# A change to a kernel

A Trainium2 kernel in raw Bass. Each change is traced through the code before it is run; then its result is given, and at the end why.

## The inputs

From the reference program:

~~~python
D_MODEL = 2048
BATCH = 1
SEQ = 256
DEPTH = 1
HEAD_DIM = 128
N_HEADS = D_MODEL // HEAD_DIM
N_HEADS_SB = N_HEADS // 2
N_HEADS_DIL = N_HEADS - N_HEADS_SB
D_SB = N_HEADS_SB * HEAD_DIM
D_DIL = N_HEADS_DIL * HEAD_DIM
QKV_WIDTH = 3 * (D_SB + D_DIL)
DILATED_BRANCHES = ((128, 1), (512, 4), (2048, 16))
QUERY_BLOCK = 128
D_FF = 5504
CONV_WIDTH = 3
ROPE_THETA = 10000.0
RMS_EPS = 1e-6
MIX_WIDTH = D_MODEL
LRU_WIDTH = MIX_WIDTH // 2
GMLP_WIDTH = MIX_WIDTH - LRU_WIDTH
IN_WIDTH = 2 * LRU_WIDTH + 2 * GMLP_WIDTH
LRU_HEADS = 8
LRU_HEAD_DIM = LRU_WIDTH // LRU_HEADS
CONV_WIDTH_2 = 4
CONV_LEFT = 2
LRU_C = 8.0
GMLP_HEADS = 8
GMLP_HEAD_DIM = GMLP_WIDTH // GMLP_HEADS
CHUNK = 128
PEER_HEADS = 8
PEER_KEYS = 128
PEER_EXPERTS = PEER_KEYS * PEER_KEYS
PEER_TOPK = 16
PEER_QDIM = 256
PEER_HALF = PEER_QDIM // 2
PEER_BLOCK = 128
EPS = 1e-6
_drawn_inputs = setup_inputs
def setup_inputs(seed=0):
    out = dict(first_inputs(seed))
    for name, value in second_inputs(seed + 1).items():
        if name != "x":
            out[name + "_2"] = value
    return out
def setup_inputs(seed=0):
    import zlib
    import numpy as np
    out = dict(_drawn_inputs(seed))
    spreads = {}
    factors = {'mix_norm_g_2': 3.428,
     'lru_b_a_2': 32.302,
     'lru_b_x_2': 8.0,
     'gmlp_ln_g_2': 35.243,
     'gmlp_ln_b_2': 38.586,
     'ffn_norm_g_2': 30.168,
     'final_norm_g_2': 8.019,
     'conv_b_2': 2.908,
     'gmlp_b_s_2': 3.747}
    for name, (base, spread) in spreads.items():
        noise = np.random.default_rng([zlib.crc32(name.encode()), seed]).standard_normal(out[name].shape)
        drawn = base * np.exp(spread * noise) if base else spread * noise
        out[name] = __import__('jax').numpy.asarray(drawn.astype(out[name].dtype))
    for name, factor in factors.items():
        out[name] = (out[name] * factor).astype(out[name].dtype)
    return out
~~~

## The kernel

This version passes the check below. Parts that the changes do not touch are left out, as marked.

~~~python
import concourse.bass as bass
from concourse import mybir
import numpy as np
F32 = mybir.dt.float32
F32R = mybir.dt.float32r
U32 = mybir.dt.uint32
F16 = mybir.dt.float16
ALU = mybir.AluOpType
ACT = mybir.ActivationFunctionType
# ... lines 10 to 16 stand in the diff
NF = FF // 128
EPS = 1e-6
# ... lines 19 to 22 left out
NR, NQ, LA = 3, 8, 4
RANGES = [(0, 43), (43, 86), (86, 128)]
NI = 43
# ... lines 26 to 38 left out
P_U, P_VV = [], []
# ... lines 40 to 46 left out
def on_pool(u):
    g = 2 * u
    if P_IN <= g < P_WO2:
# ... lines 50 to 68 stand in the diff
    return slice(fb * 512, (fb + 1) * 512)
class Mat:
    def __init__(self, at, name, kb, n=KC):
        self.h = at(name + "h", kb, [128, n, T], F32R)
        self.l = at(name + "l", kb + n, [128, n, T], F32R)
def build(nc, A, out):
    sems = {}
    def S(name):
        if name not in sems:
            sems[name] = nc.alloc_semaphore("s_" + name)
        return sems[name]
    def at(name, kb, shape, dt=F32):
        return nc.alloc_sbuf_tensor_at(name, shape, dt, offset=BASE + int(kb * KB))
    RA, RB, RC = 78, 110, 142
    x = at("x", 0, [128, 2, D])
    raw = [at(f"raw{i}", 16 + 8 * i, [128, 4, 512]) for i in range(NR)]
    hiR = at("hiR", 40, [128, NQ, 512], F32R)
    loR = at("loR", 56, [128, NQ, 512], F32R)
    ident = at("ident", 72, [128, 128])
# ... lines 88 to 90 left out
    lv = at("lv", 74.625, [128, 96])
    lz = at("lz", 75.125, [128, 96])
# ... lines 93 to 99 stand in the diff
    QK = at("QK", RC + 16, [128, 4, 2, T])
    am_sb = at("am_sb", RC + 24, [128, 384])
# ... lines 102 to 133 left out
    lT = [at(f"lT{i}", RC + 48.5 + 9 * i, [128, 2, T]) for i in range(2)]
    lQ = [at(f"lQ{i}", RC + 50.5 + 9 * i, [128, 2, T]) for i in range(2)]
# ... lines 136 to 159 stand in the diff
    skT = at("skT", o + 8, [128, 16, 128])
    sc = [at(f"sc{i}", o + 16 + i, [128, 2, 128]) for i in range(2)]
# ... lines 162 to 165 left out
    ixu = at("ixu", o + 23.25, [128, 2, 2, 8, 16], U32)
    pos = at("pos", o + 25.25, [128, 2, 8, 16], U32)
    io16 = at("io16", o + 26.25, [128, 16])
    eq = at("eq", o + 26.375, [128, 128, 16])
# ... lines 170 to 177 stand in the diff
        tiles += [A[name][i] for i in range(n)]
    for a, b in RANGES:
        tiles += [A["u"][i] for i in range(a, b)] + [A["v"][i] for i in range(a, b)]
# ... lines 181 to 190 left out
    def split_hi(e, g):
# ... lines 192 to 196 left out
        if g >= NQ:
            e.wait_ge(S("piece"), g - NQ + 2)
        e.copy(hiR[:, r:r + 2, :], raw[n % NR][:, q:q + 2, :]).then_inc(S("hi"), 1)
    def split_lo(e, g, pool=False):
        if g >= NP or g % 2 or on_pool(g // 2) != pool:
            return
        n, r, q = g // 4, g % NQ, g % 4
        e.wait_ge(S("hi"), g // 2 + 1)
        e.tensor_tensor(loR[:, r:r + 2, :], raw[n % NR][:, q:q + 2, :], hiR[:, r:r + 2, :].bitcast(F32),
                        ALU.subtract).then_inc(S("lo_pool" if pool else "lo_dve"), 1)
    def wait_piece(e, g):
        if on_pool(g // 2):
# ... lines 209 to 223 stand in the diff
        hi, lo = hiR[:, g % NQ, :], loR[:, g % NQ, :]
        for tb in range(2):
# ... lines 226 to 229 left out
        m.then_inc(S("piece"), 1)
# ... lines 231 to 237 left out
    def dve_norm_scale(e, i, q):
        if q == 0:
            e.wait_ge(S(norm_load[i][0]), norm_load[i][1])
        for tb in range(2):
            e.scalar_tensor_tensor(norm_tmp[i][:, tb, quarter(q)], x[:, tb, quarter(q)], norm_rs[i][:, tb:tb + 1],
                                   norm_gain[i][:, quarter(q)], ALU.mult, ALU.mult).then_inc(S("ntmp"), 1)
    def pe_norm_turn(e, i, q):
        for tb in range(2):
# ... lines 246 to 254 left out
        for tb in range(2):
# ... lines 256 to 259 left out
        for tb in range(2):
# ... lines 261 to 271 left out
    def act_root(e, n, ss):
        e.activation(ss[:, 2:4], ss[:, 0:2], ACT.Sqrt, bias=eps, scale=1.0 / D).then_inc(S("sqrt"), 1)
# ... lines 274 to 277 left out
    def dve_sum_parts(e, n, col):
        e.reduce_sum(st[:, col + 8:col + 10], st[:, col:col + 8].rearrange("p (a b) -> p a b", a=2),
                     AX.X).then_inc(S("part"), 1)
# ... lines 281 to 286 left out
    def dve_out_evac(e, i, fb, end):
        cs = quarter(fb)
        if fb == 0:
            e.wait_ge(S(out_load[i][0]), out_load[i][1])
        e.wait_ge(S("piece"), end)
# ... lines 292 to 296 left out
    def act_out_square(e, i, fb, end):
        for tb in (1, 0):
# ... lines 299 to 303 left out
            e.activation(out_junk[i][:, tb, :], bank[out_banks[i][fb][tb]][:, :], ACT.Square,
                         accum_out=st[:, c:c + 1]).then_inc(S("fsq"), 1)
    def dve_branch(e, i):
# ... lines 307 to 311 left out
        for tb in range(2):
            for fb in range(4):
                cs = quarter(fb)
                e.scalar_tensor_tensor(x[:, tb, cs], out_fo[i][:, tb, cs], st[:, col + 12 + tb:col + 13 + tb],
                                       x[:, tb, cs], ALU.mult, ALU.add).then_inc(S("xb"), 1)
# ... lines 317 to 319 left out
    def act_branch(e, i):
        col = out_col[i]
        e.wait_ge(S("part"), 1 + 2 * i)
        act_root(e, 1 + 2 * i, st[:, col + 8:col + 14])
        for tb in range(2):
            for fb in range(4):
                e.wait_ge(S("xb"), 8 * i + 4 * tb + fb + 1)
                c = col + 16 + 4 * tb + fb
                e.activation(out_fo[i][:, tb, quarter(fb)], x[:, tb, quarter(fb)], ACT.Square,
                             accum_out=st[:, c:c + 1]).then_inc(S("xsq"), 1)
        e.wait_ge(S("part"), 2 + 2 * i)
# ... lines 331 to 402 left out
    def act_attention(e, s):
        j, left = divmod(s - 4, 4)
# ... lines 405 to 785 left out
        for tb in range(2):
# ... lines 787 to 807 left out
    def act_layer_norm(e, s):
        for tb in range(2):
            d = s - 2 * tb
            if d == 3:
                e.wait_ge(S("ln_c"), tb + 1)
                for i in range(2):
                    jk = (lR if i == 0 else lI)[tb][:, :, :].rearrange("p a t -> p (a t)")
                    e.activation(jk, gv[:, tb, quarter(i)], ACT.Square, accum_out=ln(tb, 4 + i)).then_inc(S("ln_sq"), 1)
# ... lines 816 to 818 left out
    def pool_layer_norm(e, s):
        for tb in range(2):
            if s - 2 * tb == 9:
# ... lines 822 to 824 left out
                e.tensor_tensor(gv[:, tb, :], gv[:, tb, :], lnb[:, :], ALU.add).then_inc(S("ln_out"), 1)
# ... lines 826 to 828 left out
    def pe_choice(e, s):
# ... lines 830 to 842 left out
        for n in range(2):
            if s - (DEC0 + DECP * n) == 13:
# ... lines 845 to 847 left out
                else:
                    e.wait_ge(S("sel"), 1)
# ... lines 850 to 852 left out
    def act_choice(e, s):
        c, d = divmod(s - 4, 4)
        if d == 0 and 0 <= c < 16:
            e.wait_ge(S("piece"), P_Q + 4 * c + 4)
            e.copy(qT[c][:, :], bank[c % 4][:, 0:T]).then_inc(S("qT"), 1)
        h, d = divmod(s - TK0, TKP)
        if d == 1 and 0 <= h < 8:
            for tb in range(2):
# ... lines 861 to 863 left out
                e.copy(sc[tb][:, :, :].rearrange("p a b -> p (a b)"), bank[4 + tb][:, 0:T]).then_inc(S("tk_cp"), 1)
        for n, tb in enumerate((1, 0)):
# ... lines 866 to 869 left out
            elif d == 14:
                e.wait_ge(S("d_tr"), n + 1)
                for i in range(2):
                    e.copy(selb[:, i, half(tb)], bank[4][:, i * 128:(i + 1) * 128]).then_inc(S("sel_ij"), 1)
                e.mul(selb[:, 2, half(tb)], bank[4][:, 256:384], 4096.0).then_inc(S("sel_g"), 1)
    def dve_choice(e, s):
        lo8, hi8 = slice(0, 8), slice(8, 16)
        chains = [(0, 0), (0, 1), (1, 0), (1, 1)]
        for h in range(8):
# ... lines 879 to 898 left out
            elif d == 7:
                for tb in range(2):
                    e.tensor_tensor(cand[tb][:, :, :], v16[tb][:, 0, :].unsqueeze(2).to_broadcast([128, 16, 16]),
                                    v16[tb][:, 1:2, :].to_broadcast([128, 16, 16]), ALU.add).then_inc(S("tk"), 1)
# ... lines 903 to 922 left out
        for n, tb in enumerate((1, 0)):
            d = s - (DEC0 + DECP * n)
            pa, pb, xi, xj, I_, J_, e1, g_ = fl
# ... lines 926 to 930 left out
            if d == 0:
# ... lines 932 to 938 stand in the diff
                e.wait_ge(S("dec"), 16 * n + 2)
                e.tensor_copy(pa[:, :], pu).then_inc(S("dec"), 1)
                e.wait_ge(S("dec"), 16 * n + 3)
                e.scalar_tensor_tensor(pb[:, :], pa[:, :], -16.0, pb[:, :], ALU.mult, ALU.add).then_inc(S("dec"), 1)
# ... lines 943 to 955 left out
            elif d in (3, 6):
                e.wait_ge(S("dec"), 16 * n + (7 if d == 3 else 11))
                e.reduce_sum((I_ if d == 3 else J_)[:, :], eq[:, :, :], AX.X).then_inc(S("dec"), 1)
            elif d == 7:
                e.tensor_tensor(v2(e1), bv, bv[:, :, 0:1].to_broadcast([128, 8, 16]), ALU.subtract).then_inc(S("dec"), 1)
            elif d == 9:
                e.wait_ge(S("d_exp"), n + 1)
                e.reduce_sum(sm, v2(e1), AX.X).then_inc(S("dec"), 1)
                e.wait_ge(S("dec"), 16 * n + 14)
                e.reciprocal(rc, sm).then_inc(S("dec"), 1)
# ... lines 966 to 986 stand in the diff
    def dve_gates(e, r, s):
        i0, i1 = RANGES[r]
        ni = i1 - i0
        for n in gate_at(r, s):
            k, v = NG * r + n, n % 2
            ts = slice(4 * n, 4 * n + 4)
            if k == 0:
                e.wait_ge(S("sel"), 2)
# ... lines 995 to 999 left out
            e.tensor_tensor(OI[v][:, :, 0:ni], selb[:, 0, ts].unsqueeze(2).to_broadcast([128, 4, ni]),
                            ioh[:, None, i0:i1].to_broadcast([128, 4, ni]), ALU.is_equal).then_inc(S("g_oi"), 1)
# ... lines 1002 to 1005 left out
    def pe_gates(e, r, s):
        ni = RANGES[r][1] - RANGES[r][0]
        for n in gate_at(r, s - 2):
            k, v, b = NG * r + n, n % 2, u_bank(r) + 2 + n % 2
            e.wait_ge(S("g_og"), k + 1)
            if n >= 2:
                e.wait_ge(S("g_ev"), k - 1)
# ... lines 1013 to 1017 left out
    def act_gates(e, r, s):
        ni = RANGES[r][1] - RANGES[r][0]
        for n in gate_at(r, s - 3):
            k, b = NG * r + n, u_bank(r) + 2 + n % 2
# ... lines 1022 to 1164 stand in the diff
            pe_norm_turn(e, 0, q)
        for fb in range(4):
# ... lines 1167 to 1181 left out
        for n, (fb, k) in enumerate(WO_ORDER):
# ... lines 1183 to 1207 left out
        for fb in range(4):
# ... lines 1209 to 1217 left out
        for fb in range(2):
# ... lines 1219 to 1234 left out
        for fb in range(4):
# ... lines 1236 to 1250 left out
        for c in range(16):
# ... lines 1252 to 1255 left out
            for q in range(4):
                if c == 0:
                    e.wait_ge(S("nlo"), 24 + 2 * q + 2)
                stationary(e, P_Q + 4 * c + q, q, XA, bank[c % 4][:, 0:T])
                pe_choice(e, 4 * c + q)
        for r, (i0, i1) in enumerate(RANGES):
# ... lines 1262 to 1290 stand in the diff
        e.activation(tmp0[:, 0, :], x[:, 0, :], ACT.Square, accum_out=ss[:, 0:1]).then_inc(S("x0sq"), 1)
        split_hi(e, 0)
# ... lines 1293 to 1312 left out
        for n in range(64):
            split_hi(e, P_WO + n + LA)
            act_attention(e, 128 + n)
            for fb, end in ((0, 30), (1, 31), (2, 47)):
                if n == end + 1:
# ... lines 1318 to 1320 left out
                    e.wait_ge(S("piece"), P_WO + end + 1)
                    act_out_square(e, 0, fb, P_WO + end + 1)
        e.wait_ge(S("piece"), P_UP)
# ... lines 1324 to 1331 left out
        for n in range(4 * NF):
            split_hi(e, P_DN + n + LA)
            act_ffn(e, 8 * NF + n)
            if n % NF == 0 and n:
                e.wait_ge(S("piece"), P_DN + n)
                act_out_square(e, 1, n // NF - 1, P_DN + n)
        e.wait_ge(S("piece"), P_GV)
# ... lines 1339 to 1358 left out
        e.wait_ge(S("part"), 5)
# ... lines 1360 to 1365 left out
        for r, (i0, i1) in enumerate(RANGES):
            n = 4 * (i1 - i0)
            for s in range(n):
# ... lines 1369 to 1392 stand in the diff
        pair = (2 * (fb % 2), 2 * (fb % 2) + 1)
        e.wait_ge(S("piece"), P_V + 16 * fb + 16)
        for tb in range(2):
            e.copy(vt[:, tb, quarter(fb)], bank[pair[tb]][:, :]).then_inc(S("vt"), 1)
    def act_gv(e, fb):
        e.wait_ge(S("piece"), P_GV + 16 * fb + 16)
        for tb in range(2):
            e.activation(gv[:, tb, quarter(fb)], bank[2 * fb + tb][:, :], ACT.Gelu_apprx_tanh).then_inc(S("gv"), 1)
    def act_x2_square(e, fb):
        for tb in range(2):
            e.wait_ge(S("x2"), 2 * fb + tb + 1)
            if fb:
# ... lines 1405 to 1418 stand in the diff
        e.memset(cst[:, 1:2], 1.0).then_inc(S("cst"), 1)
        e.wait_ge(S("x1"), 16)
        e.scalar_tensor_tensor(tmp0[:, 1, :], x[:, 1, :], 1.0, x[:, 1, :], ALU.mult, ALU.mult,
                               accum_out=ss[:, 1:2]).then_inc(S("x1sq"), 1)
# ... lines 1423 to 1483 left out
        for r, (i0, i1) in enumerate(RANGES):
            n = 4 * (i1 - i0)
            for s in range(n):
# ... lines 1487 to 1518 stand in the diff
        for tb in range(2):
            e.tensor_tensor(x[:, tb, quarter(fb)], x[:, tb, quarter(fb)], bank[2 * (fb % 2) + tb][:, :],
                            ALU.add).then_inc(S("x2"), 1)
    def dve_lambda(e, i):
# ... lines 1523 to 1529 left out
        if n == 0:
            e.tensor_scalar(z2, e_, 2.0, None, ALU.add).then_inc(S("lam"), 1)
# ... lines 1532 to 1537 left out
        elif n == 4:
            e.tensor_scalar(pl, z2, 1.0 / 17, 1.0 / 15, ALU.mult, ALU.add).then_inc(S("lam"), 1)
        elif 5 <= n < 19:
            if n % 2:
                e.tensor_tensor(pl, pl, z2, ALU.mult).then_inc(S("lam"), 1)
            else:
                e.tensor_scalar(pl, pl, 1.0 / (13 - (n - 6)), None, ALU.add).then_inc(S("lam"), 1)
# ... lines 1545 to 1548 left out
        elif n == 21:
            e.scalar_tensor_tensor(sp_, pl, 2.0, sp_, ALU.mult, ALU.add).then_inc(S("lam"), 1)
# ... lines 1551 to 1554 left out
    def pool_program(e):
# ... lines 1556 to 1566 left out
        for n in range(64):
            split_lo(e, P_WO2 + n + LA, True)
# ... lines 1569 to 1584 stand in the diff
        load(e, "x0", x[:, 0, :], A["x"][0])
        load(e, "x1", x[:, 1, :], A["x"][1])
        load(e, "gp", gp[:, :], A["g_pre_mix"].partition_broadcast(128))
# ... lines 1588 to 1593 left out
        for n in range(NR, NT):
# ... lines 1595 to 1604 left out
            elif n == P_DN // 4 + 4:
                e.wait_ge(S("piece"), P_DN)
                load(e, "ffn_const", g3[:, :], A["g_post_ffn"].partition_broadcast(128))
                load(e, "ffn_const", g4[:, :], A["g_mix2"].partition_broadcast(128))
            elif n == P_GV // 4 + 4:
                e.wait_ge(S("piece"), P_GV)
# ... lines 1611 to 1617 left out
            elif n == P_WO2 // 4 + 7:
                e.wait_ge(S("gm_lo"), 8)
                load(e, "peer_const", g5[:, :], A["g_ffn2"].partition_broadcast(128))
                load(e, "peer_const", skT[:, :, :], A["skT"])
                load(e, "peer_const", io16[:, :], A["iota"][0:16].partition_broadcast(128))
                load(e, "peer_const", ioh[:, :], A["iota_h"].partition_broadcast(128))
# ... lines 1624 to 1637 stand in the diff
                        e.wait_ge(S("gates"), 2 * p + i + 1)
                        load(e, f"lw{i}", lw[i][:, :, :], A["lw"][2 * p + 2 + i])
# ... lines 1640 to 1646 stand in the diff
    act_program(nc.scalar)
    dve_program(nc.vector)
    pool_program(nc.gpsimd)
def _constants():
# ... lines 1651 to 1659 left out
    for window, dil in ((128, 1), (512, 4), (2048, 16)):
        same = (qq - kk) % dil == 0
        dist = (qq - kk) // dil
# ... lines 1663 to 1668 stand in the diff
    cos, sin = np.cos(ang).T, np.sin(ang).T
    c["cosT"] = np.concatenate([cos, cos], 0)
    c["sinT"] = np.concatenate([-sin, sin], 0)
# ... lines 1672 to 1685 left out
def kernel(**inputs):
    import concourse.bacc as _bacc
    from concourse.bass_utils import run_bass_kernel_spmd as _run
    I = {n: np.asarray(a) for n, a in inputs.items()}
# ... lines 1690 to 1717 left out
    a["w_in2"] = _stat(np.concatenate(blocks, 1))
    a["w_out2"] = _mov(I["w_out_2"][0], [(fb, k) for fb in range(4) for k in WO2_ORDER])
    a["w_q"] = _stat(I["peer_w_q_2"][0])
# ... lines 1721 to 1729 stand in the diff
                       0).transpose(1, 2, 0, 3)
    c8 = lambda v: v.reshape(-1, 8, 128).transpose(2, 0, 1).reshape(128, -1)
    a["lv"] = np.concatenate([c8(I["conv_w_2"][0]), c8(I["conv_b_2"][0]), c8(I["lru_b_a_2"][0]),
# ... lines 1733 to 1744 left out
~~~

## The check

Each version is built for the chip and then run in the instruction-level simulator with its race detector on. The run must end, and the outputs must be finite and agree with the reference within bounds. A version can fail by a data race, a semaphore race, a deadlock, NaN or inf, wrong values, a read of memory that it has not written, or a refusal by the build. The simulator fills memory that was never written with NaN and refuses most reads of bytes that still belong to an earlier tile.

## Change 1, to the kernel above

~~~diff
--- before.py
+++ after.py
@@ -10,7 +10,7 @@
 AX = mybir.AxisListType
 D = 2048
 T = 256
-TS = 64
+TS = 32
 TD = T - TS
 KC = D // 128
 FF = 5504
@@ -50,19 +50,17 @@
         return u % 6 == 0
     if P_Q <= g < P_U[0]:
         return u % 3 == 0
-    for r, (a, b) in enumerate(RANGES):
-        if P_U[r] <= g < P_VV[r]:
-            return u % 2 == 0
-        if P_VV[r] <= g < P_VV[r] + 4 * (b - a):
-            return u % 3 == 0
     return False
 LO_COUNT, _n = [], {True: 0, False: 0}
 for _u in range(NP // 2):
     _n[on_pool(_u)] += 1
     LO_COUNT.append((_n[False], _n[True]))
-ROWS = TS
-SLOT = {90 + int(6.9 * k): k for k in range(2 * ROWS + 1)}
-LAST_SLOT = max(SLOT)
+ROWS = 128 * TS // 128
+NROW = 2 * ROWS
+PLACES = [P_U[r] + 4 + 10 * k for r in (1, 2) for k in range((16, 15)[r - 1])]
+PLACES += [P_VV[r] + NI + 3 + int(3.5 * k) for r in range(3) for k in range((36, 36, 26)[r])]
+SLOT = {p - P_U[0]: k for k, p in enumerate(sorted(PLACES))}
+assert len(SLOT) == 2 * NROW + 1
 def half(tb):
     return slice(tb * 128, (tb + 1) * 128)
 def quarter(fb):
@@ -93,7 +91,8 @@
     st = at("st", 75.5, [128, 256])
     eps, one = cst[:, 0:1], cst[:, 1:2]
     XA, XB = Mat(at, "XA", RA), Mat(at, "XB", RB)
-    bank = [nc.alloc_psum_tensor(f"ps{i}", [128, 512], F32) for i in range(8)]
+    ps = nc.alloc_psum_tensor("ps", [128, 8, 512], F32)
+    bank = [ps[:, i, :] for i in range(8)]
     gp = at("gp", RC, [128, D])
     tmp0 = at("tmpx", RB, [128, 2, D])
     vt = at("vt", RC, [128, 2, D])
@@ -136,24 +135,26 @@
     lX = [at(f"lX{i}", RC + 52.5 + 9 * i, [128, T]) for i in range(2)]
     gm = [at(f"gm{i}", RC + 62.5 + i, [128, T]) for i in range(2)]
     junk3 = at("junk3", RB + 28, [128, 2, 512])
-    ring = [at(f"ring{i}", 8 * i, [128, D]) for i in range(2)]
+    XAx = at("XAx", RA, [128, 2, KC, T], F32R)
+    ring = [at(f"ring{i}", 4 * i, [128, 1024]) for i in range(2)]
     SG = NI * TD / 256
-    S_, ah = at("S_", RB, [128, NI, TD]), at("ah", RB, [128, NI, TD], F32R)
-    G_, al = at("G_", RB + SG, [128, NI, TD]), at("al", RB + SG, [128, NI, TD], F32R)
+    S_, G_ = at("S_", RB, [128, NI, TD]), at("G_", RB + SG, [128, NI, TD])
+    hl = at("hl", RB, [128, 2, NI, TD], F32R)
+    ah, al = hl[:, 0, :, :], hl[:, 1, :, :]
     tmp3 = at("tmp4", RB, [128, 2, D])
     o = RB + 2 * SG
     OJ = [at(f"OJ{i}", o + i, [128, 4, 128], F16) for i in range(2)]
     OI = [at(f"OI{i}", o + 2 + 0.375 * i, [128, 4, NI], F16) for i in range(2)]
     OG = [at(f"OG{i}", o + 2.75 + 0.6875 * i, [128, 2, 4, NI], F16) for i in range(2)]
-    o = RB + 2 * SG + 6.25
+    o = RB + 2 * SG + 4.125
     selb = at("selb", o, [128, 4, T], F16)
     ioh = at("ioh", o + 2, [128, 128], F16)
     hrep, vsum = at("hrep", o + 2.25, [128, D]), at("vsum", o + 2.25, [128, D])
-    yT = at("yT", o + 10.25, [128, KC, TD])
-    idx = at("idx", o + 22.25, [128, ROWS], U32)
-    gs = at("gs", o + 22.5, [128, ROWS])
-    dots = at("dots", o + 22.75, [128, ROWS])
-    gated = at("gated", o + 23, [128, ROWS])
+    yT = [at("yT0", 8, [128, 8, TD]), at("yT1", o + 10.25, [128, 8, TD])]
+    idx = at("idx", 15, [128, ROWS, 2], U32)
+    gs = at("gs", 15.25, [128, ROWS])
+    dots = at("dots", 15.375, [128, ROWS, 2])
+    gated = at("gated", 15.625, [128, ROWS])
     o = RB + SG
     qT = [at(f"qT{i}", o - 16 + i, [128, T]) for i in range(16)]
     g5 = at("g5", o, [128, D])
@@ -170,8 +171,10 @@
     fl = [at(f"fl{i}", o + 34.375 + i / 2, [128, 128]) for i in range(8)]
     S_BUSY = int((SG - 16) * 256 / TD)
     xd = nc.dram_tensor("x_mid", [2, 128, D], F32)
+    xr = at("xr", RA, [128, 2, D])
     gf = at("gf", RA + 16, [128, D])
-    ot = at("ot", RA, [128, 2, D])
+    junk4 = at("junk4", RA + 24, [128, 3, 512])
+    sel4 = at("sel4", RA + 30, [128, 128])
     tiles = []
     for name, n in (("w_in_v", 16), ("w_in_qk", 32), ("w_out", 16), ("w_up", 86), ("w_down", 43), ("w_gv", 8),
                     ("w_in2", 24), ("w_out2", 16), ("w_q", 16)):
@@ -209,15 +212,25 @@
             e.wait_ge(S("lo_pool"), LO_COUNT[g // 2][1])
         else:
             e.wait_ge(S("lo_dve"), LO_COUNT[g // 2][0])
-    def stationary(e, g, q, X, dst, nt=T):
+    def experts_in(e, g, q, dst):
+        wait_piece(e, g)
+        hi, lo = hiR[:, g % NQ, :], loR[:, g % NQ, :]
+        both = dst[:, 0:2 * TD].rearrange("p (a t) -> p a t", a=2)
+        for j in range(4):
+            k = 4 * q + j
+            wh, wl = hi[:, j * 128:(j + 1) * 128], lo[:, j * 128:(j + 1) * 128]
+            e.matmul(both, wh, XAx[:, :, k, 0:TD], start=(k == 0), stop=False, skip_group_check=True)
+            m = e.matmul(dst[:, 0:TD], wl, XAx[:, 0, k, 0:TD], start=False, stop=(k == KC - 1), skip_group_check=True)
+        m.then_inc(S("piece"), 1)
+    def stationary(e, g, q, X, dst):
         wait_piece(e, g)
         hi, lo = hiR[:, g % NQ, :], loR[:, g % NQ, :]
         for j in range(4):
             k = 4 * q + j
             wh, wl = hi[:, j * 128:(j + 1) * 128], lo[:, j * 128:(j + 1) * 128]
-            e.matmul(dst, wh, X.h[:, k, 0:nt], start=(k == 0), stop=False)
-            e.matmul(dst, wh, X.l[:, k, 0:nt], start=False, stop=False)
-            m = e.matmul(dst, wl, X.h[:, k, 0:nt], start=False, stop=(k == KC - 1))
+            e.matmul(dst, wh, X.h[:, k, :], start=(k == 0), stop=False)
+            e.matmul(dst, wh, X.l[:, k, :], start=False, stop=False)
+            m = e.matmul(dst, wl, X.h[:, k, :], start=False, stop=(k == KC - 1))
         m.then_inc(S("piece"), 1)
     def moving(e, g, xh, xl, dsts, first, last):
         wait_piece(e, g)
@@ -932,7 +945,7 @@
                 e.wait_ge(S("tk"), 32 * 8)
                 if n:
                     e.wait_ge(S("sel"), 1)
-                    e.wait_ge(S("sp_ix"), 5)
+                    e.wait_ge(S("sp_ix"), 2 + 3 * (128 // TS))
                 e.tensor_copy(pb[:, :], pu).then_inc(S("dec"), 1)
                 e.wait_ge(S("dec"), 16 * n + 1)
                 e.tensor_scalar(pu, pu, 4, None, ALU.logical_shift_right).then_inc(S("dec"), 1)
@@ -966,21 +979,24 @@
                 e.wait_ge(S("dec"), 16 * n + 15)
                 e.tensor_tensor(v2(g_), v2(e1), rc.unsqueeze(2).to_broadcast([128, 8, 16]), ALU.mult).then_inc(S("dec"), 1)
             elif d == 10 and n == 0:
-                hi_, ids = slice(TD - 128, 128), xi
+                own, ids = slice(TD - 128, 128), xi
                 e.wait_ge(S("dec"), 16)
-                e.scalar_tensor_tensor(ids[hi_, :], I_[hi_, :], 128.0, J_[hi_, :], ALU.mult, ALU.add).then_inc(
+                e.scalar_tensor_tensor(ids[own, :], I_[own, :], 128.0, J_[own, :], ALU.mult, ALU.add).then_inc(
                     S("sp_ix"), 1)
                 e.wait_ge(S("sp_ix"), 1)
-                for j in range(2):
-                    ps, cs = slice(TS * j, TS * j + TS), slice(ROWS * j, ROWS * j + ROWS)
-                    e.tensor_copy(idx[ps, :], ids[hi_, cs]).then_inc(S("sp_ix"), 1)
-                    e.tensor_copy(gs[ps, :], g_[hi_, cs]).then_inc(S("sp_ix"), 1)
+                e.tensor_scalar(ids[own, :], ids[own, :], 2.0, None, ALU.mult).then_inc(S("sp_ix"), 1)
+                e.wait_ge(S("sp_ix"), 2)
+                for j in range(128 // TS):
+                    part, cs = slice(TS * j, TS * j + TS), slice(ROWS * j, ROWS * j + ROWS)
+                    e.tensor_copy(idx[part, :, 0], ids[own, cs]).then_inc(S("sp_ix"), 1)
+                    e.tensor_scalar(idx[part, :, 1], ids[own, cs], 1.0, None, ALU.add).then_inc(S("sp_ix"), 1)
+                    e.tensor_copy(gs[part, :], g_[own, cs]).then_inc(S("sp_ix"), 1)
             elif d == 14:
                 e.wait_ge(S("sel_g"), n + 1)
                 e.scalar_tensor_tensor(selb[:, 3, half(tb)], bank[4][:, 256:384], 4096.0, selb[:, 2, half(tb)],
                                        ALU.mult, ALU.subtract).then_inc(S("sel"), 1)
     GATE0 = [DEC0 + 2 * DECP + 2 - 4 * 16, 1, 1]
-    GATE_STEP = [2.3, 3.3, 3.2]
+    GATE_STEP = [2.0, 2.8, 2.7]
     NG = TD // 4
     def gate_at(r, s):
         return [n for n in range(NG) if GATE0[r] + int(GATE_STEP[r] * n) == s]
@@ -1022,143 +1038,174 @@
             e.wait_ge(S("g_mm"), k + 1)
             e.mul(G_[:, 0:ni, 4 * n:4 * n + 4], bank[b][:, 0:4 * ni].rearrange("p (t i) -> p i t", t=4),
                   1.0 / 4096).then_inc(S("g_ev"), 1)
-    def pool_act(e, r, p):
-        i, odd = divmod(p + 8, 2)
+    def act_u_part(e, r, s):
+        i, left = divmod(s - 5, 4)
         i0, i1 = RANGES[r]
-        if odd or not 0 <= i < i1 - i0:
+        if left or not 0 <= i < i1 - i0:
             return
-        e.wait_ge(S("s_gelu"), i0 + i + 1)
-        if i == 0:
-            e.wait_ge(S("g_ev"), NG * (r + 1))
-        e.tensor_tensor(G_[:, i, :], S_[:, i, :], G_[:, i, :], ALU.mult).then_inc(S("gated_s"), 1)
+        e.wait_ge(S("piece"), P_U[r] + 4 * i + 4)
+        if r == 0 and i == 0:
+            e.wait_ge(S("hrep"), 16 * (128 // TS))
+        elif r == 0 and i == S_BUSY:
+            e.wait_ge(S("sel"), 2)
+        e.copy(S_[:, i, :], bank[u_bank(r) + i % 2][:, TD:2 * TD]).then_inc(S("u_part"), 1)
+    def dve_u_sum(e, r, s):
+        i, left = divmod(s - 6, 4)
+        i0, i1 = RANGES[r]
+        if left or not 0 <= i < i1 - i0:
+            return
+        e.wait_ge(S("u_part"), i0 + i + 1)
+        e.tensor_tensor(S_[:, i, :], S_[:, i, :], bank[u_bank(r) + i % 2][:, 0:TD], ALU.add).then_inc(S("u_sum"), 1)
+    def act_gelu(e, r, s):
+        i, left = divmod(s - 8, 4)
+        i0, i1 = RANGES[r]
+        if left or not 0 <= i < i1 - i0:
+            return
+        e.wait_ge(S("u_sum"), i0 + i + 1)
+        e.activation(S_[:, i, :], S_[:, i, :], ACT.Gelu_apprx_tanh).then_inc(S("s_gelu"), 1)
+    def dve_gated(e, r, p):
+        i0, i1 = RANGES[r]
+        i = p + 12
+        if 0 <= i < i1 - i0 - 1:
+            todo = [i]
+        elif i == i1 - i0 + 1:
+            todo = [i1 - i0 - 1]
+        else:
+            return
+        for i in todo:
+            e.wait_ge(S("s_gelu"), i0 + i + 1)
+            if i == 0:
+                e.wait_ge(S("g_ev"), NG * (r + 1))
+            e.tensor_tensor(G_[:, i, :], S_[:, i, :], G_[:, i, :], ALU.mult).then_inc(S("gated_s"), 1)
     def act_act(e, r, p):
-        i, odd = divmod(p + 6, 2)
+        i = p + 9
         i0, i1 = RANGES[r]
-        if odd or not 0 <= i < i1 - i0:
+        if not 0 <= i < i1 - i0:
             return
         e.wait_ge(S("gated_s"), i0 + i + 1)
         e.copy(ah[:, i, :], G_[:, i, :]).then_inc(S("a_hi"), 1)
     def dve_act(e, r, p):
-        i, odd = divmod(p + 5, 2)
+        i = p + 7
         i0, i1 = RANGES[r]
-        if odd or not 0 <= i < i1 - i0:
+        if not 0 <= i < i1 - i0:
             return
         e.wait_ge(S("a_hi"), i0 + i + 1)
         e.tensor_tensor(al[:, i, :], G_[:, i, :], ah[:, i, :].bitcast(F32), ALU.subtract).then_inc(S("a_lo"), 1)
     def u_bank(r):
         return 4 * (r % 2)
-    def v_bank(r, h, b):
-        return (u_bank(r) + 4 * (1 - h)) % 8 + b
-    def experts_out(e, r, h, i, w):
+    def v_bank(r, f):
+        return (u_bank(r) + 4 * (1 - f % 2)) % 8
+    def experts_out(e, r, f, i):
         i0, i1 = RANGES[r]
-        g = P_VV[r] + 2 * (i1 - i0) * h + 2 * i + w
+        g = P_VV[r] + (i1 - i0) * f + i
         wait_piece(e, g)
         hi, lo = hiR[:, g % NQ, :], loR[:, g % NQ, :]
         for j in range(4):
-            c = 4 * w + j
             wh, wl = hi[:, j * 128:(j + 1) * 128], lo[:, j * 128:(j + 1) * 128]
-            dst = bank[v_bank(r, h, c // 2)][:, TD * (c % 2):TD * (c % 2) + TD]
-            e.matmul(dst, wh, ah[:, i, :], start=(i == 0 and c % 2 == 0), stop=False, skip_group_check=True)
-            e.matmul(dst, wh, al[:, i, :], start=False, stop=False, skip_group_check=True)
-            m = e.matmul(dst, wl, ah[:, i, :], start=False, stop=(i == i1 - i0 - 1), skip_group_check=True)
+            b = bank[v_bank(r, f) + j]
+            e.matmul(b[:, 0:2 * TD].rearrange("p (a t) -> p a t", a=2), wh, hl[:, :, i, :], start=(i == 0), stop=False,
+                     skip_group_check=True)
+            m = e.matmul(b[:, 0:TD], wl, hl[:, 0, i, :], start=False, stop=(i == i1 - i0 - 1), skip_group_check=True)
         m.then_inc(S("piece"), 1)
-    def v_sum(e, r, h, b, add):
-        n = 2 * (RANGES[r][1] - RANGES[r][0])
-        e.wait_ge(S("piece"), P_VV[r] + n * (h + 1) - (b < 2))
-        to = yT[:, 8 * h + 2 * b:8 * h + 2 * b + 2, :]
-        ps = bank[v_bank(r, h, b)][:, 0:2 * TD].rearrange("p (c t) -> p c t", c=2)
-        if add:
-            e.wait_ge(S("v_sum"), 8 * (r - 1) + 4 * h + b + 1)
-            e.tensor_tensor(to, to, ps, ALU.add).then_inc(S("v_sum"), 1)
+    def dve_v_sum(e, r, s):
+        f, d = divmod(s, RANGES[r][1] - RANGES[r][0])
+        if d != 1 or not 1 <= f <= 4:
+            return
+        f -= 1
+        e.wait_ge(S("piece"), P_VV[r] + (RANGES[r][1] - RANGES[r][0]) * (f + 1))
+        to = yT[f // 2][:, 4 * (f % 2):4 * (f % 2) + 4, :]
+        b = v_bank(r, f)
+        if r:
+            e.wait_ge(S("v_sum"), 8 * (r - 1) + 2 * f + 2)
+            e.tensor_tensor(to, to, ps[:, b:b + 4, 0:TD], ALU.add).then_inc(S("v_sum"), 1)
         else:
-            e.copy(to, ps).then_inc(S("v_sum"), 1)
-    def act_v_sum(e, r, s):
-        n = 2 * (RANGES[r][1] - RANGES[r][0])
-        for h in range(2):
-            for b in range(4):
-                if r == 0 and s == n * (h + 1) + 1 + b // 2:
-                    v_sum(e, r, h, b, False)
-    def dve_v_sum(e, r, s):
-        n = 2 * (RANGES[r][1] - RANGES[r][0])
-        for h in range(2):
-            for b in range(4):
-                if r and s == n * (h + 1) + 1 + b // 2:
-                    v_sum(e, r, h, b, True)
+            e.tensor_copy(to, ps[:, b:b + 4, 0:TD]).then_inc(S("v_sum"), 1)
+        e.wait_ge(S("v_sum"), 8 * r + 2 * f + 1)
+        e.tensor_tensor(to, to, ps[:, b:b + 4, TD:2 * TD], ALU.add).then_inc(S("v_sum"), 1)
+    def row_of(s):
+        k = SLOT.get(s, NROW)
+        return None if k == NROW else k - (k > NROW)
     def pool_rows(e, s):
-        k = SLOT.get(s - 1, -1)
+        m = row_of(s - 1)
         todo = []
-        if s == min(SLOT) - 16:
-            e.wait_ge(S("sp_ix"), 5)
+        if s == min(SLOT) - 14:
+            e.wait_ge(S("sp_ix"), 2 + 3 * (128 // TS))
             e.wait_ge(S("x_out"), 16)
             todo = [0, 1]
-        elif k >= 0 and k != ROWS:
-            m = k - (k > ROWS)
-            if m + 2 < 2 * ROWS:
-                e.wait_ge(S("sp_use"), m + 1)
-                todo = [m + 2]
+        elif m is not None and m + 2 < 2 * NROW:
+            e.wait_ge(S("sp_use"), m + 1)
+            todo = [m + 2]
         for m in todo:
-            e.indirect_dma_start(ring[m % 2][:, :], None, A["u_rows" if m < ROWS else "v_rows"],
-                                 bass.IndirectOffsetOnAxis(ap=idx[:, m % ROWS:m % ROWS + 1], axis=0)).then_inc(
+            e.indirect_dma_start(ring[m % 2][:, :], None, A["u_rows" if m < NROW else "v_rows"],
+                                 bass.IndirectOffsetOnAxis(ap=idx[:, m % NROW // 2, m % 2:m % 2 + 1], axis=0)).then_inc(
                 S(f"row{m % 2}"), 16)
     def act_rows(e, s):
-        if SLOT.get(s - 1) == ROWS:
-            e.wait_ge(S("sp_use"), ROWS)
-            e.activation(gated[:, :], dots[:, :], ACT.Gelu_apprx_tanh).then_inc(S("sp_gelu"), 1)
+        if SLOT.get(s - 2) == NROW:
+            e.wait_ge(S("sp_dot"), 1)
+            e.activation(gated[:, :], gated[:, :], ACT.Gelu_apprx_tanh).then_inc(S("sp_gelu"), 1)
     def dve_rows(e, s):
-        k = SLOT.get(s)
-        if k is not None and k < ROWS:
-            e.wait_ge(S(f"row{k % 2}"), 16 * (k // 2 + 1))
-            if k == 0:
-                e.wait_ge(S("hrep"), 32)
-            rg = ring[k % 2][:, :]
-            e.scalar_tensor_tensor(rg, rg, 1.0, hrep[:, :], ALU.mult, ALU.mult, accum_out=dots[:, k:k + 1]).then_inc(
-                S("sp_use"), 1)
-        elif k is not None and k > ROWS:
-            m, j = k - 1, k - 1 - ROWS
+        m = row_of(s)
+        if m is not None:
             e.wait_ge(S(f"row{m % 2}"), 16 * (m // 2 + 1))
-            rg = ring[m % 2][:, :]
-            if j == 0:
+            rg, cs = ring[m % 2][:, :], slice(1024 * (m % 2), 1024 * (m % 2) + 1024)
+            j = m % NROW // 2
+            if m < NROW:
+                if m == 0:
+                    e.wait_ge(S("hrep"), 16 * (128 // TS))
+                e.scalar_tensor_tensor(rg, rg, 1.0, hrep[:, cs], ALU.mult, ALU.mult,
+                                       accum_out=dots[:, j, m % 2:m % 2 + 1]).then_inc(S("sp_use"), 1)
+            elif j == 0:
                 e.wait_ge(S("sp_a"), 1)
-                e.tensor_scalar(vsum[:, :], rg, gated[:, 0:1], None, ALU.mult).then_inc(S("sp_use"), 1)
+                e.tensor_scalar(vsum[:, cs], rg, gated[:, 0:1], None, ALU.mult).then_inc(S("sp_use"), 1)
             else:
-                e.wait_ge(S("sp_use"), m)
-                e.scalar_tensor_tensor(vsum[:, :], rg, gated[:, j:j + 1], vsum[:, :], ALU.mult, ALU.add).then_inc(
+                e.wait_ge(S("sp_use"), m - 1)
+                e.scalar_tensor_tensor(vsum[:, cs], rg, gated[:, j:j + 1], vsum[:, cs], ALU.mult, ALU.add).then_inc(
                     S("sp_use"), 1)
-        if SLOT.get(s - 3) == ROWS:
+        if SLOT.get(s) == NROW:
+            e.wait_ge(S("sp_use"), NROW)
+            e.tensor_tensor(gated[:, :], dots[:, :, 0], dots[:, :, 1], ALU.add).then_inc(S("sp_dot"), 1)
+        if SLOT.get(s - 3) == NROW:
             e.wait_ge(S("sp_gelu"), 1)
-            e.wait_ge(S("sp_ix"), 5)
-            e.wait_ge(S("sp_use"), ROWS)
+            e.wait_ge(S("sp_ix"), 2 + 3 * (128 // TS))
             e.tensor_tensor(gated[:, :], gated[:, :], gs[:, :], ALU.mult).then_inc(S("sp_a"), 1)
-    Y_Q = [144, 148]
-    def pe_y_turn(e, fq):
-        e.wait_ge(S("v_sum"), 16 + 2 * fq + 2)
-        if fq >= 2:
-            e.wait_ge(S("xacc"), 2 * (fq - 2) + 2)
+    Y_AT = [NI - 1 + 26 + (NI - 1) * f for f in range(3)]
+    def y_bank(f, tb):
+        return v_bank(2, f) + tb
+    def pe_y_turn(e, f):
+        e.wait_ge(S("v_sum"), 16 + 2 * f + 2)
         for tb, n in ((0, 128), (1, TD - 128)):
-            b = v_bank(2, 0, 2 * (fq % 2) + tb)
             for j in range(4):
-                m = e.transpose(bank[b][0:n, j * 128:(j + 1) * 128], yT[:, 4 * fq + j, 128 * tb:128 * tb + n], ident[:, :])
+                m = e.transpose(bank[y_bank(f, tb)][0:n, j * 128:(j + 1) * 128],
+                                yT[f // 2][:, 4 * (f % 2) + j, 128 * tb:128 * tb + n], ident[:, :])
             m.then_inc(S("y_tr"), 1)
-    def dve_y_sum(e, fq):
-        cs = quarter(fq)
+    def pe_rows_sum(e):
+        e.wait_ge(S("sp_use"), 2 * NROW)
+        e.wait_ge(S("end_const"), 48)
+        for f in range(4):
+            m = e.matmul(bank[v_bank(2, 2) + f][:, :], sel4[:, :], vsum[:, quarter(f)], start=True, stop=True)
+        m.then_inc(S("sp_sum"), 1)
+    def dve_rows_sum(e):
+        e.wait_ge(S("sp_sum"), 1)
+        own = slice(TD - 128, 128)
+        e.wait_ge(S("end_const"), 48)
+        for f in range(4):
+            e.tensor_tensor(xr[own, 1, quarter(f)], xr[own, 1, quarter(f)], bank[v_bank(2, 2) + f][own, :],
+                            ALU.add).then_inc(S("sp_x"), 1)
+    def dve_y_sum(e, f):
+        cs = quarter(f)
         for tb, n in ((0, 128), (1, TD - 128)):
-            b = v_bank(2, 0, 2 * (fq % 2) + tb)
-            e.wait_ge(S("y_tr"), 2 * fq + tb + 1)
-            e.tensor_tensor(x[0:n, tb, cs], x[0:n, tb, cs], bank[b][0:n, :], ALU.add).then_inc(S("xacc"), 1)
-    def dve_rows_sum(e):
-        e.wait_ge(S("x_in"), 16)
-        e.wait_ge(S("sp_use"), 2 * ROWS)
-        hi_ = slice(TD - 128, 128)
-        e.tensor_tensor(x[hi_, 1, :], x[hi_, 1, :], vsum[TS:2 * TS, :], ALU.add).then_inc(S("sp_x"), 1)
-        e.wait_ge(S("sp_x"), 1)
-        e.tensor_tensor(x[hi_, 1, :], x[hi_, 1, :], vsum[0:TS, :], ALU.add).then_inc(S("sp_x"), 1)
-    def act_x_square(e, fq):
+            e.wait_ge(S("y_tr"), 2 * f + tb + 1)
+            if f == 0:
+                e.wait_ge(S("end_const"), 48)
+            e.tensor_tensor(xr[0:n, tb, cs], xr[0:n, tb, cs], bank[y_bank(f, tb)][0:n, :], ALU.add).then_inc(
+                S("xacc"), 1)
+    def act_x_square(e, f):
         for tb in range(2):
-            e.wait_ge(S("xacc"), 2 * fq + tb + 1)
+            e.wait_ge(S("xacc"), 2 * f + tb + 1)
             if tb:
-                e.wait_ge(S("sp_x"), 2)
-            e.activation(ot[:, tb, quarter(fq)], x[:, tb, quarter(fq)], ACT.Square,
-                         accum_out=st[:, 120 + 4 * tb + fq:121 + 4 * tb + fq]).then_inc(S("xfsq"), 1)
+                e.wait_ge(S("sp_x"), 4)
+            e.activation(junk4[:, tb, :], xr[:, tb, quarter(f)], ACT.Square,
+                         accum_out=st[:, 120 + 4 * tb + f:121 + 4 * tb + f]).then_inc(S("xfsq"), 1)
     def pe_program(e):
         e.wait_ge(S("ident"), 16)
         for q in range(4):
@@ -1262,29 +1309,35 @@
             n = i1 - i0
             for i in range(n):
                 if r and i == 0:
-                    e.wait_ge(S("v_sum"), 8 * r - 4)
+                    e.wait_ge(S("v_sum"), 8 * r - 2)
                 if r == 0 and i == 0:
                     e.wait_ge(S("qT"), 16)
                 if i >= 2:
-                    e.wait_ge(S("s_gelu"), i0 + i - 1)
+                    e.wait_ge(S("u_sum"), i0 + i - 1)
                 for q in range(4):
-                    stationary(e, P_U[r] + 4 * i + q, q, XA, bank[u_bank(r) + i % 2][:, 0:TD], TD)
+                    experts_in(e, P_U[r] + 4 * i + q, q, bank[u_bank(r) + i % 2])
                     if r == 0:
                         pe_choice(e, 64 + 4 * i + q)
                     pe_gates(e, r, 4 * i + q)
-            e.wait_ge(S("v_sum"), 8 * r)
-            e.wait_ge(S("s_gelu"), i1)
-            e.wait_ge(S("g_ev"), NG * (r + 1))
-            for h in range(2):
+            for f in range(4):
+                if f == 0:
+                    e.wait_ge(S("v_sum"), 8 * r)
+                elif f == 1:
+                    e.wait_ge(S("u_sum"), i1)
+                    e.wait_ge(S("g_ev"), NG * (r + 1))
+                else:
+                    e.wait_ge(S("v_sum"), 8 * r + 2 * f - 2)
+                    if r == 2:
+                        e.wait_ge(S("xacc"), 2 * f - 2)
                 for i in range(n):
-                    if h == 0:
+                    if f == 0:
                         e.wait_ge(S("a_lo"), i0 + i + 1)
-                    for w in range(2):
-                        experts_out(e, r, h, i, w)
-                        if r == 2 and 2 * n * h + 2 * i + w in Y_Q:
-                            pe_y_turn(e, Y_Q.index(2 * n * h + 2 * i + w))
-        for fq in range(2, 4):
-            pe_y_turn(e, fq)
+                    experts_out(e, r, f, i)
+                    for y in range(3):
+                        if r == 2 and n * f + i == Y_AT[y]:
+                            pe_y_turn(e, y)
+        pe_rows_sum(e)
+        pe_y_turn(e, 3)
     def act_program(e):
         ss = st[:, 0:6]
         e.wait_ge(S("x0"), 16)
@@ -1369,24 +1422,22 @@
                 split_hi(e, P_U[r] + s + LA)
                 if r == 0:
                     act_choice(e, 64 + s)
-                if r:
-                    act_v_sum(e, r - 1, P_U[r] - P_VV[r - 1] + s)
-                if s % 4 == 0 and s:
-                    act_gelu(e, r, i0 + s // 4 - 1)
+                act_u_part(e, r, s)
+                act_gelu(e, r, s)
                 act_gates(e, r, s)
                 act_act(e, r, s - n)
                 act_rows(e, P_U[r] - P_U[0] + s)
-            act_gelu(e, r, i1 - 1)
             for s in range(n):
                 split_hi(e, P_VV[r] + s + LA)
+                if s < 5:
+                    act_u_part(e, r, n + s)
+                    act_gelu(e, r, n + s)
                 act_act(e, r, s)
-                act_v_sum(e, r, s)
                 act_rows(e, P_VV[r] - P_U[0] + s)
-                for fq in range(2):
-                    if r == 2 and s == Y_Q[fq] + 8:
-                        act_x_square(e, fq)
-        for fq in range(2, 4):
-            act_x_square(e, fq)
+                for f in range(3):
+                    if r == 2 and s == Y_AT[f] + 8:
+                        act_x_square(e, f)
+        act_x_square(e, 3)
         e.wait_ge(S("part"), 6)
         act_root(e, 6, st[:, 128:134])
     def act_values(e, fb):
@@ -1405,14 +1456,6 @@
                 e.wait_ge(S("x2sq"), 2 * fb + tb - 1)
             e.activation(junk3[:, tb, :], x[:, tb, quarter(fb)], ACT.Square,
                          accum_out=st[:, 88 + 4 * tb + fb:89 + 4 * tb + fb]).then_inc(S("x2sq"), 1)
-    def act_gelu(e, r, i):
-        i0 = RANGES[r][0]
-        e.wait_ge(S("piece"), P_U[r] + 4 * (i - i0) + 4)
-        if i == 0:
-            e.wait_ge(S("hrep"), 32)
-        elif i == S_BUSY:
-            e.wait_ge(S("sel"), 2)
-        e.activation(S_[:, i - i0, :], bank[u_bank(r) + (i - i0) % 2][:, 0:TD], ACT.Gelu_apprx_tanh).then_inc(S("s_gelu"), 1)
     def dve_program(e):
         ss = st[:, 0:6]
         e.memset(cst[:, 0:1], EPS).then_inc(S("cst"), 1)
@@ -1487,32 +1530,35 @@
                 split_lo(e, P_U[r] + s + LA)
                 if r == 0:
                     dve_choice(e, 64 + s)
-                if r:
+                else:
                     dve_v_sum(e, r - 1, P_U[r] - P_VV[r - 1] + s)
+                dve_u_sum(e, r, s)
                 dve_gates(e, r, s)
+                dve_gated(e, r, s - n)
                 dve_act(e, r, s - n)
                 dve_rows(e, P_U[r] - P_U[0] + s)
             for s in range(n):
                 split_lo(e, P_VV[r] + s + LA)
+                if s < 4:
+                    dve_u_sum(e, r, n + s)
+                dve_gated(e, r, s)
                 dve_act(e, r, s)
-                dve_v_sum(e, r, s)
+                if s < n:
+                    dve_v_sum(e, r, s)
                 dve_rows(e, P_VV[r] - P_U[0] + s)
-                if r == 2 and s == Y_Q[0]:
-                    dve_rows_sum(e)
-                for fq in range(2):
-                    if r == 2 and s == Y_Q[fq] + 5:
-                        dve_y_sum(e, fq)
-        for b in range(4):
-            v_sum(e, 2, 1, b, True)
-        for fq in range(2, 4):
-            dve_y_sum(e, fq)
+                for f in range(3):
+                    if r == 2 and s == Y_AT[f] + 4:
+                        dve_y_sum(e, f)
+        dve_v_sum(e, 2, 4 * (RANGES[2][1] - RANGES[2][0]) + 1)
+        dve_rows_sum(e)
+        dve_y_sum(e, 3)
         e.wait_ge(S("xfsq"), 8)
         dve_sum_parts(e, 6, 120)
         dve_root(e, 6, st[:, 128:134])
-        e.wait_ge(S("gf"), 16)
+        e.wait_ge(S("end_const"), 48)
         for tb in range(2):
             for fb in range(4):
-                e.scalar_tensor_tensor(ot[:, tb, quarter(fb)], x[:, tb, quarter(fb)], st[:, 132 + tb:133 + tb],
+                e.scalar_tensor_tensor(xr[:, tb, quarter(fb)], xr[:, tb, quarter(fb)], st[:, 132 + tb:133 + tb],
                                        gf[:, quarter(fb)], ALU.mult, ALU.mult).then_inc(S("y_out"), 1)
     def dve_x2(e, fb):
         e.wait_ge(S("piece"), P_WO2 + 16 * fb + 16)
@@ -1569,16 +1615,8 @@
             pool_mixer(e, 96 + n)
         for s in range(64):
             split_lo(e, P_Q + s + LA, True)
-        for r, (i0, i1) in enumerate(RANGES):
-            n = 4 * (i1 - i0)
-            for s in range(n):
-                split_lo(e, P_U[r] + s + LA, True)
-                pool_act(e, r, s - n)
-                pool_rows(e, P_U[r] - P_U[0] + s)
-            for s in range(n):
-                split_lo(e, P_VV[r] + s + LA, True)
-                pool_act(e, r, s)
-                pool_rows(e, P_VV[r] - P_U[0] + s)
+        for s in range(P_VV[2] + 4 * (RANGES[2][1] - RANGES[2][0]) - P_U[0]):
+            pool_rows(e, s)
     def load(e, name, dst, src):
         e.dma_start(dst, src).then_inc(S(name), 16)
     def sp_program(e):
@@ -1624,14 +1662,13 @@
             elif n == P_Q // 4 + 4:
                 e.wait_ge(S("ntmp"), 32)
                 load(e, "x_out", xd.ap().rearrange("t p d -> p t d"), x[:, :, :])
-                for j in range(2):
+                for j in range(128 // TS):
                     load(e, "hrep", hrep[TS * j:TS * j + TS, :], tmp3[TD - 128:128, 1, :])
-            elif n == (P_U[0] + LAST_SLOT + LA) // 4 + 2:
-                e.wait_ge(S("sp_use"), 2 * ROWS)
-                load(e, "x_in", x[:, :, :], xd.ap().rearrange("t p d -> p t d"))
             elif n == P_VV[2] // 4 + 4:
                 e.wait_ge(S("piece"), P_VV[2])
-                load(e, "gf", gf[:, :], A["g_final"].partition_broadcast(128))
+                load(e, "end_const", gf[:, :], A["g_final"].partition_broadcast(128))
+                load(e, "end_const", sel4[:, :], A["sel4"])
+                load(e, "end_const", xr[:, :, :], xd.ap().rearrange("t p d -> p t d"))
             for p in range(3):
                 if n == P_IN // 4 + 6 * p + 10:
                     for i in range(2):
@@ -1640,7 +1677,7 @@
         for n in range(4):
             tb, cs = n // 2, slice(1024 * (n % 2), 1024 * (n % 2) + 1024)
             e.wait_ge(S("y_out"), 2 * n + 2)
-            e.dma_start(out[tb][:, cs], ot[:, tb, cs]).then_inc(S("out"), 16)
+            e.dma_start(out[tb][:, cs], xr[:, tb, cs]).then_inc(S("out"), 16)
         e.wait_ge(S("out"), 64)
     sp_program(nc.sync)
     pe_program(nc.tensor)
@@ -1663,6 +1700,7 @@
         count += same & (qq >= kk) & (dist <= window // dil)
     m = np.concatenate([count[0:128, 0:128], count[128:256, :]], 1)
     c["mul_dl"] = m
+    c["sel4"] = (TD - 128 + k % TS == q).astype(f)
     c["am_dl"] = np.where(m > 0, 0.0, NEG)
     inv = (np.float32(10000.0) ** (-np.arange(0, 128, 2, dtype=f) / f(128))).astype(f)
     ang = (np.arange(T, dtype=f)[:, None] * inv[None, :]).astype(f)
@@ -1721,9 +1759,10 @@
     a["u"] = np.ascontiguousarray(I["peer_u_2"][0].reshape(128, 128, KC, 128).transpose(0, 3, 2, 1)).reshape(
         128, 128, 2048)
     v = I["peer_v_2"][0].reshape(128, 128, 4, 512)
-    a["v"] = np.stack([v[i, :, 2 * h + w] for i0, i1 in RANGES for h in range(2) for i in range(i0, i1)
-                       for w in range(2)]).reshape(-1, 4, 128, 512).transpose(0, 2, 1, 3).reshape(128, 128, 2048)
-    a["u_rows"], a["v_rows"] = I["peer_u_2"][0], I["peer_v_2"][0]
+    a["v"] = np.stack([v[i, :, f] for i0, i1 in RANGES for f in range(4) for i in range(i0, i1)]).reshape(
+        -1, 4, 128, 512).transpose(0, 2, 1, 3).reshape(128, 128, 2048)
+    a["u_rows"] = I["peer_u_2"][0].reshape(-1, 1024)
+    a["v_rows"] = I["peer_v_2"][0].reshape(-1, 1024)
     a["skT"] = I["peer_sub_keys_2"][0].reshape(16, 128, 128).transpose(2, 0, 1)
     a["wsT"] = I["gmlp_w_s_2"][0].transpose(2, 0, 1)
     a["lw"] = np.stack([I["lru_w_a_2"][0][0], I["lru_w_a_2"][0][1], I["lru_w_x_2"][0][0], I["lru_w_x_2"][0][1]],
~~~

### Trace

1. Hunks in diff order.
 - Constants: `TS` 64→32, so `TD` = 224.
 - `on_pool` loses its U/V ranges. `ROWS` = 32, `NROW` = 64, and `SLOT` is built from `PLACES`.
 - PSUM: one tensor `ps` [128,8,512], `bank[i]` views of it.
 - SBUF: `XAx` over XA; `ring` is two 4 KiB slots at 0 and 4; `hl` with views `ah`/`al`; `yT` split at 8 and o+10.25; `idx`, `gs`, `dots`, `gated` at 15 to 15.75; `xr`, `junk4`, `sel4` in RA.
 - PE: `experts_in` added, `stationary` loses `nt`.
 - Choice: index doubling, four partition groups, `sp_ix` reaching 14.
 - Gate steps shortened.
 - Expert pipeline: `act_u_part`, `dve_u_sum`, `act_gelu`, `dve_gated`, new `experts_out`, `dve_v_sum`.
 - Rows: `row_of`, `pool_rows`, `act_rows`, `dve_rows`, new semaphore `sp_dot`.
 - End: `pe_rows_sum`, `dve_rows_sum`, `xr` as accumulator and output, `end_const`.
 - Program loops, SP loads, host layouts `sel4`, `v`, `u_rows`, `v_rows`.

2. Space. `SG` = 43·224/256 = 37.625. `S_` is 110 to 147.625 and `G_` ends at 185.25. OJ, OI and OG end at 189.375; `selb` ends 191.375, `ioh` 191.625, `hrep` 199.625, `yT1` (7 KiB) 206.625. The old `gm` already ended at 142+64.5 = 206.5. Growth is 0.125 KiB; `BASE` is left out, so no total can be formed.

3. Choice scratch. With o = 147.625, `fl` ends at 147.625+38.375 = 186, which overlaps `OJ` from 185.25. Does a gate overwrite live `fl`? `dve_gates` at k == 0 has `e.wait_ge(S("sel"), 2)`, which follows both decodes. Closed. `selb` at 189.375 lies past `fl`.

4. Indices. `ids` is multiplied by 2.0, and copies go to `idx[part, :, 0]` and, plus 1, to `idx[part, :, 1]`. Host `u_rows` is `reshape(-1, 1024)`, so expert e is rows 2e and 2e+1. Values stay below 32768, exact in fp32. Increments of `sp_ix`: 1+1+4·3 = 14, equal to `2 + 3 * (128 // TS)`. Partition starts 0, 32, 64, 96 each have 32 rows and one tensor input. Closed.

5. Who else holds bytes 15 to 15.75 KiB? That is the tail of `x[:, 1, :]`, which `load(e, "x_out", ...)` reads by DMA. `idx` and `gs` are written at `d == 10` after waits on `dec` and `sp_ix` only. The printed wait for `x_out` is on Pool at `min(SLOT) - 14`, which itself follows `sp_ix` 14. No printed DVE line waits for `x_out` before these writes. The Trainium skill says DMA completion is not FIFO per issuing engine. The DMA is issued at weight tile P_Q//4+4, while the write comes after the sixteen `qT` columns and the top-k of eight heads, so in time the store has very likely landed. Some DVE lines are left out. This stays a possible race.

6. Count of slots. `PLACES` has 16+15 U places and 36+36+26 V places, 129 = 2·64+1; the assert holds if they are distinct. U places run to 4+150 = 154 < 172. V places start at offset 46 and end at 46+int(122.5) = 168 < 172; the last range ends at 46+87 = 133 < 168. Pieces run U0, V0, U1, V1, U2, V2, as the `tiles` loop puts them. Closed.

7. Sorted order gives k = 0..35 in V0, 36..51 in U1, 52..87 in V1. The middle marker k = 64 is V1 place 64−52 = 12: offset 46+int(42.0) = 88. The next, k = 65, is place 13: 46+int(45.5) = 91. The gap is 3 steps.

8. `row_of` maps k = 64 to None and k = 65 to m = 64. First trip, k = 0: m = 0 waits `row0` ≥ 16 and `hrep` ≥ 64 (four loads of 16); Pool issued rows 0 and 1 at `min(SLOT) - 14`. Middle trip, m = 10: Pool issued it after `sp_use` ≥ 9, and DVE waits `row0` ≥ 96. Both hold.

9. The marker in `dve_rows`. Call P the step of k = 64.
 - At step P, `SLOT.get(s) == NROW`: DVE waits `sp_use` ≥ 64, adds the two dot halves into `gated`, and increments `sp_dot`.
 - At step P+2, ACT has `SLOT.get(s - 2) == NROW`, waits `sp_dot`, and increments `sp_gelu`.
 - At step P+3, DVE has `SLOT.get(s - 3) == NROW`, waits `sp_gelu`, multiplies by `gs`, and increments `sp_a`.

10. Does row m = 64 come before that multiplication? Step P+3 is the slot of k = 65, so the same call of `dve_rows` has m = 64. The row block stands first in the function. There `m < NROW` is false and j = 64 % 64 // 2 = 0, so it emits `e.wait_ge(S("sp_a"), 1)`. Only afterwards does the call reach `SLOT.get(s - 3) == NROW`, whose `tensor_tensor` holds the one increment of `sp_a`.

11. Could another instruction raise `sp_a`? The only `.then_inc(S("sp_a"), 1)` printed is that one, on the same Vector queue behind the wait. The Trainium skill gives VectorE a strict FIFO queue, and the sequencer reads instructions in order, so the multiplication cannot pass the wait. DVE stops at m = 64 for ever. The old `SLOT` used int(6.9·k), with gaps of at least 6, so its `sp_a` step at marker+3 always preceded the next row.

12. Consequences. DVE no longer issues `split_lo`, so PE stops in `wait_piece` on `lo_dve` within a few pieces. ACT then stops on `piece`, and Pool on `sp_use`. SP waits on buffers that nobody frees.

13. Expert pipeline, briefly. `experts_in` writes columns 0 to 447 of one bank, 1792 bytes, within 2 KiB. The first matmul at k == 0 has `start` and covers both halves; the later `dst[:, 0:TD]` accumulates on set bits. Bank reuse waits `u_sum` ≥ i0+i−1, and `dve_u_sum` follows `u_part`, so both readers of bank i−2 are done. Closed.

14. `dve_gated` at p = −12 handles i = 0 and waits `g_ev`; `act_act` at p = −9 and `dve_act` at p = −7 follow it. The last row is handled at i = i1−i0+1, that is p = 32 for r = 0; `act_act` meets i = 42 at p = 33 and `dve_act` at p = 35. Order holds. `hl` shares its bytes with `S_` and `G_`: `ah` overwrites `S_` row i after `gated_s`, and `al` overwrites `G_` row i elementwise after `a_hi`. Closed.

15. `dve_v_sum`. For r = 0, f = 3 falls at s = 4n+1, reached in U1 through `dve_v_sum(e, r - 1, P_U[r] - P_VV[r - 1] + s)` with s = 1. For r = 1 the U2 loop takes the same `else`. Each trip adds two `v_sum`, so U entry at `8 * r - 2` means f = 0..2 of the prior range are done. Closed.

16. Ranking. The wait on `sp_a` ahead of its own producer in one in-order queue is certain on every schedule. The suspected `idx` write of step 5 sits earlier in the program and could be reported first as a race, but it depends on left-out lines and on how the detector judges it. The forecast is a hang, at the first `v_rows` use in range 1.

Verdict before the run: it deadlocks (chance of passing: 3 in 100).

### Result

The version read memory that it had not written, or went out of bounds.

~~~text
RuntimeError: Attempt to read data for sbuf tensor XAx_140 (id: 97) accessed memory that's potentially conflicting with
  - XAh_62 (line 79, 
~~~

## Trying a fix

The message, cut after "(line 79,", says that a read through `XAx` (id 97) meets bytes that belong to `XAh_62`. `Mat` allocates `XAh` at `RA` and `XAl` at `RA + 16`. Change 1 adds a third tensor, `XAx`, over the same 32 KiB: 2·16·256·4 bytes. The split halves are written through the `Mat` tensors, while the new `experts_in` reads `XAx[:, :, k, 0:TD]`, which nothing writes. A repair needs one tensor for writers and readers. Making `h` and `l` views of it in `Mat` keeps the addresses and the combined matmul. Two printed self-waits lie behind this: step 10's `sp_a`, and `act_x_square`, which waits for `sp_x` inside the last V loop although `dve_rows_sum` runs after it. Step 5's missing `x_out` wait is mended too.

~~~diff
--- before.py
+++ after.py
@@ -68,6 +68,6 @@
 class Mat:
     def __init__(self, at, name, kb, n=KC):
-        self.h = at(name + "h", kb, [128, n, T], F32R)
-        self.l = at(name + "l", kb + n, [128, n, T], F32R)
+        self.both = at(name + "x", kb, [128, 2, n, T], F32R)
+        self.h, self.l = self.both[:, 0, :, :], self.both[:, 1, :, :]
 def build(nc, A, out):
     sems = {}
@@ -136,5 +136,5 @@
     gm = [at(f"gm{i}", RC + 62.5 + i, [128, T]) for i in range(2)]
     junk3 = at("junk3", RB + 28, [128, 2, 512])
-    XAx = at("XAx", RA, [128, 2, KC, T], F32R)
+    XAx = XA.both
     ring = [at(f"ring{i}", 4 * i, [128, 1024]) for i in range(2)]
     SG = NI * TD / 256
@@ -981,4 +981,5 @@
             elif d == 10 and n == 0:
                 own, ids = slice(TD - 128, 128), xi
+                e.wait_ge(S("x_out"), 16)
                 e.wait_ge(S("dec"), 16)
                 e.scalar_tensor_tensor(ids[own, :], I_[own, :], 128.0, J_[own, :], ALU.mult, ALU.add).then_inc(
@@ -1145,4 +1146,8 @@
             e.activation(gated[:, :], gated[:, :], ACT.Gelu_apprx_tanh).then_inc(S("sp_gelu"), 1)
     def dve_rows(e, s):
+        if SLOT.get(s - 3) == NROW:
+            e.wait_ge(S("sp_gelu"), 1)
+            e.wait_ge(S("sp_ix"), 2 + 3 * (128 // TS))
+            e.tensor_tensor(gated[:, :], gated[:, :], gs[:, :], ALU.mult).then_inc(S("sp_a"), 1)
         m = row_of(s)
         if m is not None:
@@ -1165,8 +1170,4 @@
             e.wait_ge(S("sp_use"), NROW)
             e.tensor_tensor(gated[:, :], dots[:, :, 0], dots[:, :, 1], ALU.add).then_inc(S("sp_dot"), 1)
-        if SLOT.get(s - 3) == NROW:
-            e.wait_ge(S("sp_gelu"), 1)
-            e.wait_ge(S("sp_ix"), 2 + 3 * (128 // TS))
-            e.tensor_tensor(gated[:, :], gated[:, :], gs[:, :], ALU.mult).then_inc(S("sp_a"), 1)
     Y_AT = [NI - 1 + 26 + (NI - 1) * f for f in range(3)]
     def y_bank(f, tb):
@@ -1200,11 +1201,13 @@
             e.tensor_tensor(xr[0:n, tb, cs], xr[0:n, tb, cs], bank[y_bank(f, tb)][0:n, :], ALU.add).then_inc(
                 S("xacc"), 1)
-    def act_x_square(e, f):
-        for tb in range(2):
-            e.wait_ge(S("xacc"), 2 * f + tb + 1)
-            if tb:
-                e.wait_ge(S("sp_x"), 4)
-            e.activation(junk4[:, tb, :], xr[:, tb, quarter(f)], ACT.Square,
-                         accum_out=st[:, 120 + 4 * tb + f:121 + 4 * tb + f]).then_inc(S("xfsq"), 1)
+    def act_x_square(e, f, tb):
+        n = 4 * tb + f
+        e.wait_ge(S("xacc"), 2 * f + tb + 1)
+        if tb:
+            e.wait_ge(S("sp_x"), 4)
+        if n:
+            e.wait_ge(S("xfsq"), n)
+        e.activation(junk4[:, tb, :], xr[:, tb, quarter(f)], ACT.Square,
+                     accum_out=st[:, 120 + n:121 + n]).then_inc(S("xfsq"), 1)
     def pe_program(e):
         e.wait_ge(S("ident"), 16)
@@ -1437,6 +1440,8 @@
                 for f in range(3):
                     if r == 2 and s == Y_AT[f] + 8:
-                        act_x_square(e, f)
-        act_x_square(e, 3)
+                        act_x_square(e, f, 0)
+        act_x_square(e, 3, 0)
+        for f in range(4):
+            act_x_square(e, f, 1)
         e.wait_ge(S("part"), 6)
         act_root(e, 6, st[:, 128:134])
~~~

Writers and readers of XA now share one tensor, with no space added. The `sp_a` product precedes row 64, and the `tb = 1` squares follow `dve_rows_sum`. ACT emits the squares in the order 0 to 7, so each `xfsq` wait counts exactly the earlier ones and the total stays 8. The `x_out` store is issued long before the index writes. The risk lies in left-out uses of `Mat` that may need a tensor instead of a view, in `DEC0`, and in races never reached so far. Chance of passing: 66 in 100.

The patched version passed the check.

The run confirms that the patched version passes; it was not run on a chip. The shared tensor removes the refusal; it changes no address and adds no order. No run tested alone the moved `sp_a` product, the deferred `tb = 1` squares, or the `x_out` and `xfsq` waits, which may add unneeded order. "Two printed self-waits" is false for `sp_x`: ACT waits for DVE, so that is a cycle across engines.

## Why change 1 failed

The deciding rule is the check's: most reads of bytes that still belong to an earlier tile are refused, this matmul's among them, and ownership goes by tensor, not by address. Before the change `stationary` read `X.h` and `X.l`, the `Mat` tensors themselves, so no read crossed tensors.

The addresses are unchanged: plane 0 of `XAx` is the high half and plane 1 the low half, row for row. The printed PE `nlo` waits stand earlier in the same program. A chip would therefore read the intended values here, so for this fault only the checker objects.

The trace in hindsight. Step 13 went wrong. It tested the output of `experts_in` (banks, 1792 bytes, `u_sum`) and wrote "Closed" without asking who wrote its moving operand. Step 1 had noted "`XAx` over XA", and the first U piece precedes every expert row.

Steps 9 to 11 hold on paper: the `sp_a` wait stands ahead of its only producer. That hang was not run and lies later than the refused read; the patched version does not have it.

Step 16 ranked it first and also missed a second hang, later in the program and not run. In range 2, ACT at 68+8 = 76 of 168 pieces waits `sp_x` for 4, but `dve_rows_sum` comes after the loop, which needs ACT's later `split_hi`. The patched version leaves only the `tb = 0` squares in the loop, so it does not have this either.

The `idx` suspicion of step 5 was never shown by a run: the failing run reported only the refused read. The patched version puts an `x_out` wait ahead of those writes, which orders them; whether it was needed stays open.

To carry over. When a change adds a second allocation at an existing address, check that the bytes read through the new tensor were last written through that tensor; under this checker, most reads of correct bytes under another tensor's name are refused.
